# A change to a kernel

A Trainium2 kernel in raw Bass. Each change is traced through the code before it is run; then its result is given, and at the end why.

## The inputs

From the reference program:

~~~python
D_MODEL = 1024
BATCH = 1
SEQ = 512
DEPTH = 2
MLA_HEADS = 8
MLA_Q_LORA = 256
MLA_KV_LORA = 128
MLA_NOPE = 64
MLA_ROPE = 32
MLA_V = 64
SWA_HEADS = 8
SWA_KV_HEADS = 2
SWA_HEAD_DIM = 64
SWA_WINDOW = 128
SB_HEADS = 8
SB_HEAD_DIM = 64
D_FF = 4 * D_MODEL
BLOCK = 128
ROPE_THETA = 10000.0
EPS = 1e-6
N_BRANCHES = 3
MIX_A = MLA_HEADS * MLA_V
MIX_B = SWA_HEADS * SWA_HEAD_DIM
MIX_C = SB_HEADS * SB_HEAD_DIM
SPLIT_SIZES = (
    MLA_Q_LORA, MLA_KV_LORA, MLA_ROPE,
    SWA_HEADS * SWA_HEAD_DIM, SWA_KV_HEADS * SWA_HEAD_DIM, SWA_KV_HEADS * SWA_HEAD_DIM,
    SB_HEADS * SB_HEAD_DIM, SB_HEADS * SB_HEAD_DIM, SB_HEADS * SB_HEAD_DIM,
    N_BRANCHES * D_MODEL,
)
IN_WIDTH = sum(SPLIT_SIZES)
SPLIT_POINTS = [int(v) for v in np.cumsum(SPLIT_SIZES)[:-1]]
kernel_name = "hybrid_mla_swa_sinks_stickbreak_gated"
_drawn_inputs = setup_inputs
def setup_inputs(seed: int = 0) -> dict:
    key = jax.random.key(seed)
    ks = jax.random.split(key, 24)
    f32 = jnp.float32
    def dense(k, fan_in, fan_out):
        return jax.random.normal(k, (DEPTH, fan_in, fan_out), f32) * fan_in ** -0.5
    def gain(k, n):
        return 1.0 + 0.05 * jax.random.normal(k, (DEPTH, n), f32)
    x = jax.random.normal(ks[0], (BATCH, SEQ, D_MODEL), f32)
    start = jax.random.randint(ks[1], (BATCH, 1), 0, 1024, dtype=jnp.int32)
    positions = start + jnp.arange(SEQ, dtype=jnp.int32)[None, :]
    return {
        "x": x,
        "positions": positions,
        "g_mix_pre": gain(ks[2], D_MODEL),
        "w_in": dense(ks[3], D_MODEL, IN_WIDTH),
        "b_gate": 0.02 * jax.random.normal(ks[4], (DEPTH, N_BRANCHES * D_MODEL), f32),
        "g_q_lat": gain(ks[5], MLA_Q_LORA),
        "g_kv_lat": gain(ks[6], MLA_KV_LORA),
        "w_uq": dense(ks[7], MLA_Q_LORA, MLA_HEADS * (MLA_NOPE + MLA_ROPE)),
        "w_ukv": dense(ks[8], MLA_KV_LORA, MLA_HEADS * (MLA_NOPE + MLA_V)),
        "swa_sinks": 0.5 * jax.random.normal(ks[9], (DEPTH, SWA_HEADS), f32),
        "w_o_mla": dense(ks[10], MIX_A, D_MODEL),
        "w_o_swa": dense(ks[11], MIX_B, D_MODEL),
        "w_o_sb": dense(ks[12], MIX_C, D_MODEL),
        "w_out": dense(ks[13], D_MODEL, D_MODEL),
        "g_mix_post": gain(ks[14], D_MODEL),
        "g_mlp_pre": gain(ks[15], D_MODEL),
        "w_up": dense(ks[16], D_MODEL, D_FF),
        "w_down": dense(ks[17], D_FF, D_MODEL),
        "g_mlp_post": gain(ks[18], D_MODEL),
    }
def setup_inputs(seed=0):
    import zlib
    import numpy as np
    out = dict(_drawn_inputs(seed))
    spreads = {}
    factors = {'b_gate': 7.508, 'g_q_lat': 5.988, 'g_kv_lat': 3.084, 'swa_sinks': 7.632}
    for name, (base, spread) in spreads.items():
        noise = np.random.default_rng([zlib.crc32(name.encode()), seed]).standard_normal(out[name].shape)
        drawn = base * np.exp(spread * noise) if base else spread * noise
        out[name] = __import__('jax').numpy.asarray(drawn.astype(out[name].dtype))
    for name, factor in factors.items():
        out[name] = (out[name] * factor).astype(out[name].dtype)
    return out
~~~

## The kernel

This version passes the check below. Parts that the changes do not touch are left out, as marked.

~~~python
from contextlib import ExitStack
import concourse.bass as bass
import numpy as np
from concourse import mybir
ALU = mybir.AluOpType
ACT = mybir.ActivationFunctionType
F32 = mybir.dt.float32
F32R = mybir.dt.float32r
I32 = mybir.dt.int32
P = 128
DEPTH, D, SEQ = 2, 1024, 512
HEADS, HEAD = 8, 64
ROPE_DIM, Q_LORA, KV_LORA = 32, 256, 128
# ... lines 14 to 20 left out
PAIRS = HEADS // 2
# ... lines 22 to 71 left out
TILES = len(T)
C = {}
for _, _chunk in ORDER:
    if _chunk and _chunk not in C:
        C[_chunk] = len(C)
CHUNKS = len(C)
# ... lines 78 to 81 left out
for gc in range(3, DEPTH * CHUNKS):
    if gc not in SIDE_CHUNKS:
        FETCHED.append(gc)
    if gc + KT // 2 in SIDE_CHUNKS:
        FETCHED.append(gc + KT // 2)
IN_RING = [gc for gc in range(DEPTH * CHUNKS) if gc not in SIDE_CHUNKS]
RING_AT = {gc: n for n, gc in enumerate(IN_RING)}
# ... lines 89 to 92 left out
FIRST = [(0, 1), (1, 2), (2, 4), (4, 6), (6, 8)]
FIRST_AT = [a for a, _ in FIRST]
APART = [("mla_k", 0)] + [("mla_v", j) for j in range(NB - 1)]
# ... lines 96 to 106 stand in the diff
    for _ in range(3):
        e = 2.0 ** (7 - np.floor(np.log2(left)))
        part = np.floor(left * e) / e
        parts.append(float(part))
        left -= part
    return parts + [float(left)]
# ... lines 113 to 118 stand in the diff
SUMMED_AT = (0, SQUARES - 2, SQUARES - 2 + KT)
SUM_OF = {(POST, 0): 3, (POST, 1): 4, (MPRE, 0): 5, (MPOST, 0): 6, (MPOST, 1): 7}
SUMS_PRIOR = (0, 5, 6)
assert WINDOW == P, "a block sees itself and the one before it"
class Signal:
    def __init__(self, sem, per, now):
        self.sem, self.per, self.now = sem, per, now
    def __call__(self, n):
        return self.sem, self.per * self.now[0] + n
def trunk(nc, A_x, A_pos, A_w, A_vec, A_const, A_first, out):
    x_spill = nc.dram_tensor("x_spill", (P, KT, SEQ), F32).ap()
    now = [0]
    with ExitStack() as ctx:
        at = [nc.sbuf_base + (-nc.sbuf_base) % LINE]
        def place(name, shape, dt, offset=None):
            size = int(np.prod(shape[1:])) * 4
            if offset is None:
                offset = at[0]
                at[0] += size + (-size) % LINE
# ... lines 138 to 144 stand in the diff
        at[0] += -at[0] % ROW
        h_hi, h_lo = (place(n, [P, KT, SEQ], F32R) for n in ("h_hi", "h_lo"))
        ring = at[0]
        raw = place("raw", [P, RING, CH], F32)
# ... lines 149 to 155 stand in the diff
            col = (now[0] if layer is None else layer) * VECS + i
            return vec_all[rows, col:col + 1]
        def less_b(i):
            col = now[0] * KT + i
            return b_less[:, col:col + 1]
        r1 = at[0]
        at[0] += 49152
        o_hi = [place("o_hi0", [P, PAIRS, SEQ], F32R, r1)]
        o_lo = [place("o_lo0", [P, PAIRS, SEQ], F32R, r1 + 8192)]
        side_raw = place("side_raw", [P, 2, CH], F32, r1 + 8192)
        side_lo = place("side_lo", [P, 2, CH], F32R, r1 + 8192)
        side_hi = place("side_hi", [P, 2, CH], F32R, r1 + 24576)
        mix = place("mix", [P, KT, SEQ], F32, r1 + 32768)
        u_hi = [place("u_hi0", [P, KT, SEQ], F32R, r1)]
# ... lines 170 to 200 left out
        sp_hi = place("sp_hi", [P, CAUSAL_COLS], F32R, r2 + 24576)
        sp_lo = place("sp_lo", [P, CAUSAL_COLS], F32R, r2 + 24576 + 5120)
# ... lines 203 to 210 left out
        cst_f = place("cst_f", [P, N_CONST], F32, r1)
# ... lines 212 to 218 left out
        fb = [place("fb0", [P, CAUSAL_COLS], F32, r3), place("fb1", [P, CAUSAL_COLS], F32, r3 + 15360)]
# ... lines 220 to 238 left out
        cf = place("cf", [P, 3, SEQ], F32, r1 + 16384)
        ra = place("ra", [P, SEQ], F32, r1 + 16384 + 6144)
        rb = place("rb", [P, SEQ], F32, r1 + 16384 + 8192)
# ... lines 242 to 249 stand in the diff
        mqf = place("mqf", [P, SEQ], F32, r1 + 16384 + 14336)
        bank = [ctx.enter_context(nc.psum_tensor(f"bank{i}", [P, SEQ], F32)) for i in range(8)]
        proj, score = bank[0:2], bank[2:5]
# ... lines 253 to 255 left out
        stick = [[(bank[2], 0), (bank[3], 0), (bank[4], 0)], [(bank[5], 0), (bank[7], 0), (bank[4], 256)]]
        STICK_COLS = (512, 512, 256)
# ... lines 258 to 264 left out
        const_set = sem("const_set")
# ... lines 266 to 272 left out
        def signal(name, per):
            return Signal(sem(name), per, now)
        whi = signal("w_hi_ready", CHUNKS)
        wlo = signal("w_lo_ready", CHUNKS)
        full = signal("tile_full", TILES)
# ... lines 278 to 317 left out
        rpo_h = signal("rope_out_hi", 5)
        rpo_l = signal("rope_out_lo", 5)
        wv_h = signal("swa_v_hi", 1)
# ... lines 321 to 327 stand in the diff
        mx_all = signal("max_all", 16)
        p_exp = signal("p_exp", 40)
        p_h = signal("p_hi_ready", 24)
# ... lines 331 to 341 left out
        z_max = signal("z_max", 24)
        z_mask = signal("z_mask", 32)
        sp_h = signal("sp_hi_ready", 8)
        sp_l = signal("sp_lo_ready", 8)
        later_sum = signal("later_sum", 24)
        later_h = signal("later_hi_ready", 8)
# ... lines 348 to 353 stand in the diff
        sbo_l = signal("sb_o_lo", 4)
        mix_add = signal("mix_add", 16)
        mix_gate = signal("mix_gate", 8)
# ... lines 357 to 421 left out
        def stick_in_hi(p, i):
            return sb0_hi[:, i, :] if p == 0 and i < 2 else sb_hi[p % 2][:, i, :]
        def stick_in_lo(p, i):
            return sb0_lo[:, i, :] if p == 0 and i < 2 else sb_lo[p % 2][:, i, :]
        with nc.Block() as block:
            @block.sync
            def _(sp):
# ... lines 429 to 462 left out
            def _(pe):
                def three(o, pairs, start=True, last=True, mm=None):
                    n = len(pairs)
                    for i, ((a, al), (b, bl)) in enumerate(pairs):
                        for j, (s, m) in enumerate(((a, b), (a, bl), (al, b))):
                            mm = pe.matmul(o, s, m, start=start and i == 0 and j == 0,
                                           stop=last and i == n - 1 and j == 2, skip_group_check=True)
                    return mm
                def add(o, stationary, moving):
                    return pe.matmul(o, stationary, moving, start=False, stop=True, skip_group_check=True)
                def column_sums(to, parts):
                    for i, part in enumerate(parts):
                        mm = pe.matmul(to[:, :], cst[:, ONE, :].bitcast(F32), part, start=i == 0, stop=i + 1 == len(parts))
# ... lines 476 to 491 left out
                def keep_warm(n):
                    for _ in range(n):
                        pe.matmul(bank[2][:, :], cst[:, ONE, :], cst[:, 0:4, :], start=True, stop=True,
                                  skip_group_check=True)
# ... lines 496 to 498 left out
                def weight(c, i):
# ... lines 500 to 502 left out
                    gc, rows = now[0] * CHUNKS + c, slice(i * P, (i + 1) * P)
                    return (chunk_in(gc, w_hi, side_hi)[:, rows], chunk_in(gc, w_lo, side_lo)[:, rows])
                def tile(name, hi, lo, ready=None, halfway=None, cols=ALL):
# ... lines 506 to 508 left out
                    for t in range(KT):
# ... lines 510 to 513 left out
                        mm = three(tile_bank(name)[:, cols], [(weight(c, t), (hi[:, t, cols], lo[:, t, cols]))],
# ... lines 515 to 520 left out
                def three_halves(names, ready, j):
                    def piece(name, t, h):
                        cols = HALVES[h]
                        return three(tile_bank(name)[:, cols],
                                     [(weight(C[name], t), (h_hi[:, t, cols], h_lo[:, t, cols]))],
                                     start=t == 0 and h == 0, last=t == KT - 1)
# ... lines 527 to 529 left out
                    for h in range(2):
                        for t in range(KT):
                            pe.wait_ge(*hlo(ready + KT * h + t + 1))
                            for name in names:
                                mm = piece(name, t, h)
# ... lines 535 to 541 left out
                def three_tiles(names):
                    for t in range(KT):
# ... lines 544 to 546 left out
                        for name in names:
                            mm = three(tile_bank(name)[:, :], [(weight(C[name], t), (h_hi[:, t, :], h_lo[:, t, :]))],
# ... lines 549 to 551 left out
                def turn(name, of_name, src):
                    pe.wait_ge(*freed(of_name))
                    take_bank(name)
                    for j in range(NB):
                        tok = slice(j * P, (j + 1) * P)
                        mm = pe.matmul(tile_bank(name)[:, tok], src[:, tok], cst[:, IDENT, :].bitcast(F32), start=j == 0,
# ... lines 558 to 565 left out
                def causal_mask(to, off, b, mask):
                    if b == 1:
                        return add(to[:, off:off + SEQ].rearrange("p (j q) -> p j q", q=P)[:, 0:NB:NB - 1, :],
                                   cst[:, IDENT, :], cst[:, mask:mask + 1, :].broadcast_to([P, 2, P]))
                    return add(to[:, off:off + P], cst[:, IDENT, :], cst[:, mask, :])
                def scores(pieces, banks, keys, queries):
                    for n, (j, q0, w, b, col) in enumerate(pieces):
                        to, off = banks[b]
# ... lines 574 to 576 left out
                def less_biggest(n, pieces, banks, biggest_):
                    pe.wait_ge(*mx_all(n + 1))
                    for i, (j, q0, w, b, col) in enumerate(pieces):
                        mm = add(banks[b][:, col:col + w], cst[:, NEG_PART, :], biggest_[:, q0:q0 + w])
# ... lines 581 to 588 left out
                def values(n, pieces, vals):
# ... lines 590 to 592 left out
                    for i, (j, q0, w, b, col) in enumerate(pieces):
# ... lines 594 to 599 left out
                        mm = three(pv_bank[:, q0:q0 + w], [(vals(j), probs)], start=i == 0)
                    mm.then_inc(pv_full.sem, 1)
                def mla_q(h):
# ... lines 603 to 606 left out
                    three(tile_bank(("mla_q", h))[:, :], [(weight(c, t), (cqn_hi[:, t, :], cqn_lo[:, t, :]))
                                                          for t in range(2)]).then_inc(full.sem, 1)
                    if h % 2 == 0:
# ... lines 610 to 613 left out
                        three(k_bank(h)[:, :], [(weight(c, 2), (ckn_hi[:, :], ckn_lo[:, :]))])\
                            .then_inc(full.sem, 1)
                def mla_v(j):
# ... lines 617 to 621 left out
                    three(v_bank(j)[:, :], [((ckn_hi[:, tok], ckn_lo[:, tok]),
                                             (w_hi[:, s, 0:SEQ], w_lo[:, s, 0:SEQ]))]).then_inc(full.sem, 1)
# ... lines 624 to 647 left out
                def band_scores(t):
                    pe.wait_ge(*rpo_l(t + 2))
                    pe.wait_ge(*p_exp(banks_of(HEADS + 2 * t)))
                    for n, (j, q0, w, b, col) in enumerate(BANDED):
                        for i in range(3):
                            for r in range(2):
                                rows = slice(HEAD * r, HEAD * (r + 1))
                                pe.matmul(band[r][b][:, col:col + w], (wk_lo if i == 2 else wk_hi)[rows, j * P:(j + 1) * P],
                                          (wq_lo if i == 1 else wq_hi)[rows, t, q0:q0 + w], start=col == 0 and i == 0,
                                          stop=i == 2, skip_group_check=True)
                        if n % 2:
                            both = cst[:, MASK_CAUSAL:MASK_PREV + 1, :].rearrange("p a c -> p (a c)")
                            for r in range(2):
                                if b == 0:
                                    mm = add(band[r][0][:, :].rearrange("p (a c) -> p a c", a=2), cst[:, IDENT, :],
                                             both.unsqueeze(1).broadcast_to([P, 2, 2 * P]))
                                else:
                                    add(band[r][1][:, 0:2 * P], cst[:, IDENT, :], both)
                                    mm = add(band[r][1][:, 2 * P:3 * P], cst[:, IDENT, :], cst[:, MASK_CAUSAL, :])
                            mm.then_inc(score_full.sem, 2)
                def stick_scores(p):
                    pe.wait_ge(*sbl(2 * p + 2))
                    if p:
# ... lines 671 to 719 stand in the diff
                    pe.wait_ge(*p_l(n + 1))
                    pe.wait_ge(*pv_free(n))
                    for i, (j, q0, w, b, col) in enumerate(CAUSAL):
                        s = slice(b * SEQ + col, b * SEQ + col + w)
                        for part in (p_hi, p_lo):
                            mm = pe.matmul(pv_bank[:, q0:q0 + w], v[:, j, h % 2, :], part[:, s],
                                           start=i == 0 and part is p_hi, stop=part is p_lo, skip_group_check=True)
                    mm.then_inc(pv_full.sem, 1)
# ... lines 728 to 742 left out
                pe.matmul(bank[2][:, :], cst[:, ONE, :], cst[:, 0:4, :], start=True, stop=True,
                          skip_group_check=True).then_inc(warmed, 1)
# ... lines 745 to 811 left out
                            tile(("stick", p + 1, 0), h_hi, h_lo)
                            tile(("stick", p + 1, 1), h_hi, h_lo)
# ... lines 814 to 858 left out
            def _(act):
# ... lines 860 to 900 left out
                def soft_out(n):
                    to, rows = dn[0:HEAD, :], slice(HEAD, P)
                    if n < HEADS:
                        if n % 2:
                            to, rows = dn[HEAD:P, :], slice(0, HEAD)
# ... lines 906 to 917 left out
                def sink_exp(n):
# ... lines 919 to 921 left out
                    act.activation(dn[HEAD:P, :], bmxr[n % 2][HEAD:P, :].bitcast(F32), ACT.Exp, scale=-1.0,
                                   bias=vec(V_SINK + head, slice(HEAD, P))).then_inc(sink_e.sem, 1)
                def out_hi(n):
                    b, q = n // 2 // PAIRS, n // 2 % PAIRS
                    act.wait_ge(*pv_free(n + 1))
                    act.activation(o_hi[b][:, q, :], of[:, :], ACT.Copy).then_inc(o_h.sem, 1)
                def soft_exp(n):
                    if n < HEADS:
                        to, banks, widths, scale = s_f, score, STICK_COLS, float((HEAD + ROPE_DIM) ** -0.5)
                    else:
                        to, banks, widths, scale = bs_f[n % 2], band[n % 2], (SEQ, BANDED_COLS - SEQ), 1.0
# ... lines 933 to 938 left out
                def soft_hi(n, src, dst):
# ... lines 940 to 942 left out
                    act.activation(dst, src, ACT.Copy).then_inc(p_h.sem, 1)
                def mla_q(h):
                    act.wait_ge(*mq_f(h + 1))
                    act.activation(mq_hi[:, h % 2, :], mqf[:, :], ACT.Copy).then_inc(mq_h.sem, 1)
                    if h % 2 == 0:
                        tile_ready(("mla_k", h))
                        for s in range(2):
                            act.activation(mk_hi[0:HEAD, s, :], k_bank(h)[HEAD * s:HEAD * (s + 1), :],
                                           ACT.Copy).then_inc(mk_h.sem, 1)
# ... lines 952 to 957 left out
                def rope(n, name, scale):
# ... lines 959 to 961 left out
                    act.activation(rp_hi[:, :], tile_bank(name)[:, :], ACT.Copy, scale=scale).then_inc(rp_h.sem, 1)
                def rope_out(n, dst):
                    act.wait_ge(*rp_sum(n + 1))
                    act.activation(dst, ra[:, :], ACT.Copy).then_inc(rpo_h.sem, 1)
                def stick_in(p, i):
# ... lines 967 to 976 left out
                    act.activation(stick_in_hi(p, i), src, ACT.Copy).then_inc(sbh.sem, 1)
                def stick_ln(h):
                    b = fb[h % 2][:, :]
                    act.wait_ge(*z_exp(h + 1))
                    act.activation(b, b, ACT.Ln, bias=1.0).then_inc(z_ln.sem, 1)
                def stick_exp(h):
                    b = fb[h % 2][:, :]
                    act.wait_ge(*z_min(3 * h + 3))
                    act.activation(b, b, ACT.Exp).then_inc(z_exp.sem, 1)
                def stick_hi(h):
                    act.wait_ge(*z_mask(4 * h + 4))
                    if h > 0:
# ... lines 989 to 995 stand in the diff
                        act.wait_ge(*tail_full(3 * h + b + 1))
                        src, off = stick[h % 2][b]
                        act.activation(fb[h % 2][:, b * SEQ:b * SEQ + w], src[:, off:off + w], ACT.Exp)\
# ... lines 999 to 1004 stand in the diff
                    act.wait_ge(*pv_full(2 * HEADS + h + 1))
                    if h > 1:
                        act.wait_ge(*sbo_l(h // 2))
                    act.activation(ra[HEAD * (h % 2):HEAD * (h % 2 + 1), :], pv_bank[0:HEAD, :], ACT.Copy)                       .then_inc(sbo_part.sem, 1)
                def stick_out(p):
                    act.wait_ge(*sbo(2 * p + 2))
                    act.activation(o_hi[0][:, p, :], ra[:, :], ACT.Copy).then_inc(sbo_h.sem, 1)
                def gate_soft(t):
                    to = mix[:, t, :]
                    act.wait_ge(*freed(("gate", 0, t)))
                    act.activation(to, to, ACT.Exp, scale=-1.0, bias=less_b(t)).then_inc(gate_step.sem, 1)
# ... lines 1016 to 1018 left out
                    act.activation(to, to, ACT.Exp, scale=-1.0).then_inc(mix_gate.sem, 1)
# ... lines 1020 to 1022 left out
                def mix_high(t):
                    act.wait_ge(*mix_add(KT + t + 1))
                    act.activation(mix_hi[:, t, :], mix[:, t, :], ACT.Copy).then_inc(mix_h.sem, 1)
# ... lines 1026 to 1057 left out
                def first_high(i):
                    act.wait_ge(first_loaded[i], 16)
                    act.activation(first(w_hi, i), first(raw, i), ACT.Copy).then_inc(first_hi, 1)
# ... lines 1061 to 1079 left out
                act.sem_inc(whi.sem, 3)
                x_square(KT - 1)
                split(3)
# ... lines 1083 to 1091 stand in the diff
                for now[0] in range(DEPTH):
                    for i in range(3):
                        tile_ready(("latent", i))
                        act.activation(cf[:, i, :], tile_bank(("latent", i))[:, :], ACT.Copy)\
# ... lines 1096 to 1109 left out
                    for i, to in enumerate((cqn_hi[:, 0, :], cqn_hi[:, 1, :], ckn_hi[:, :])):
                        act.wait_ge(*hf_set(i + 1))
                        act.activation(to, hf[:, i, :], ACT.Copy).then_inc(lat_h.sem, 1)
                    act.wait_ge(*kr_sum(1))
                    for s in range(2):
                        act.activation(mk_hi[HEAD:P, s, :], ra[HEAD:P, :], ACT.Copy).then_inc(kr_hi.sem, 1)
                    mla_q(0)
                    act.wait_ge(*kr_lo(1))
                    act.activation(mk_lo[HEAD:P, 1, :], mk_lo[HEAD:P, 0, :], ACT.Copy).then_inc(kr_lo.sem, 1)
# ... lines 1119 to 1321 left out
            def _(dve):
# ... lines 1323 to 1451 left out
                def soft_out(n):
                    dve.wait_ge(*den_inv(2 * n + 2))
                    rows = slice(HEAD * (n % 2), HEAD * (n % 2 + 1))
# ... lines 1455 to 1473 left out
                def mla_qk(h):
# ... lines 1475 to 1477 left out
                    if h % 2 == 0:
                        keys = k_bank(h)
                        dve.wait_ge(*mk_h(h + 1))
                        dve.tensor_tensor(mk_lo[0:HEAD, 0, :], keys[0:HEAD, :], mk_hi[0:HEAD, 0, :].bitcast(F32),
                                          ALU.subtract).then_inc(mk_l.sem, 1)
                        dve.wait_ge(*mk_h(h + 2))
                        dve.tensor_tensor(mk_lo[0:HEAD, 1, :], keys[HEAD:P, :], mk_hi[0:HEAD, 1, :].bitcast(F32),
                                          ALU.subtract).then_inc(k_freed(h)[0], 1)
# ... lines 1486 to 1497 left out
                def rope_in(n, name, scale):
# ... lines 1499 to 1510 left out
                    dve.scalar_tensor_tensor(out=ra[:, :], in0=tile_bank(name)[:, :], scalar=scale, in1=cos_r,
                                             op0=ALU.mult, op1=ALU.mult).then_inc(free_of(name), 1)
                def rope_turn(n, name, dst, hi):
# ... lines 1514 to 1516 left out
                    dve.tensor_tensor(rb[:, :], rot_bank[:, :], sin_r, ALU.mult).then_inc(rot_used.sem, 1)
                    dve.wait_ge(*rot_used(n + 1))
                    dve.wait_ge(*freed(name))
                    dve.tensor_tensor(ra[:, :], ra[:, :], rb[:, :], ALU.add).then_inc(rp_sum.sem, 1)
                    dve.wait_ge(*rpo_h(n + 1))
                    dve.tensor_tensor(dst, ra[:, :], hi.bitcast(F32), ALU.subtract).then_inc(rpo_l.sem, 1)
# ... lines 1523 to 1525 left out
                def band_den(n):
                    dve.wait_ge(*pv_full(HEADS + n + 1))
                    dve.wait_ge(*sink_e(n + 1))
                    dve.tensor_tensor(dn[HEAD:P, :], pv_bank[HEAD:P, :], dn[HEAD:P, :], ALU.add).then_inc(den.sem, 1)
# ... lines 1530 to 1537 left out
                def stick_scaled(p, i):
                    if p or i:
                        dve.wait_ge(*sbl(2 * p + i))
                    scaled(("stick", p, i), tmp[:, :], 0.125 if i == 0 else 1.0)
                def stick_in_low(p, i):
                    dve.wait_ge(*sbh(sb_in(p, i)))
                    dve.tensor_tensor(stick_in_lo(p, i), tmp[:, :], stick_in_hi(p, i).bitcast(F32), ALU.subtract)\
                       .then_inc(sbl.sem, 1)
                def stick_v_low(p):
                    name, v = ("stick", p, 2), sb_v[p % 2]
                    dve.wait_ge(*sbh(sb_in(p, 2)))
                    dve.tensor_tensor(v[:, :, :, HEAD:P], tile_bank(name)[:, :].rearrange("p (j r d) -> p j r d", j=NB, r=2),
# ... lines 1550 to 1556 stand in the diff
                                dve.wait_ge(*sink_e(HEADS - 1 + h))
                        src, off = stick[h % 2][b]
                        dve.tensor_scalar(fb[h % 2][:, b * SEQ:b * SEQ + w], src[:, off:off + w], 40.0, None, ALU.min)\
                           .then_inc(z_min.sem, 1)
                def stick_max(h):
                    dve.wait_ge(*z_ln(h + 1))
                    for b, w in enumerate(STICK_COLS):
                        src, off = stick[h % 2][b]
                        to = fb[h % 2][:, b * SEQ:b * SEQ + w]
                        dve.tensor_tensor(to, src[:, off:off + w], to, ALU.max).then_inc(z_max.sem, 1)
                def stick_lo(h):
                    b = fb[h % 2]
# ... lines 1569 to 1587 stand in the diff
                    dve.tensor_tensor(ra[rows, :], pv_bank[HEAD:P, :], ra[rows, :], ALU.add).then_inc(sbo.sem, 1)
                    dve.wait_ge(*sbo(h + 1))
                    dve.sem_inc(pv_free.sem, 1)
                def stick_out(p):
                    dve.wait_ge(*sbo_h(p + 1))
                    dve.tensor_tensor(o_lo[0][:, p, :], ra[:, :], o_hi[0][:, p, :].bitcast(F32), ALU.subtract)\
# ... lines 1594 to 1598 left out
                def gated(b, t):
# ... lines 1600 to 1606 left out
                    dve.tensor_tensor(g, tile_bank(name)[:, :], g, ALU.mult).then_inc(free_of(name), 1)
# ... lines 1608 to 1611 left out
                def up(g):
                    for t in range(KT):
# ... lines 1614 to 1616 left out
                        if g == 1 and t == 4:
                            norm_refine(MPRE)
                            dve.tensor_tensor(rsq[:, :], rstd[:, :], rstd[:, :], ALU.mult).then_inc(rsq_set.sem, 1)
                        if g == GROUPS - 1:
# ... lines 1621 to 1623 left out
                            dve.scalar_tensor_tensor(out=relu[:, n % 2, :], in0=tile_bank(name)[:, :], scalar=0.0,
                                                     in1=rstd[:, :], op0=ALU.max, op1=ALU.mult).then_inc(free_of(name), 1)
# ... lines 1626 to 1632 left out
                        dve.tensor_tensor(u_lo[g % 2][:, t, :], usq[:, n % 2, :], u_hi[g % 2][:, t, :].bitcast(F32),
                                          ALU.subtract).then_inc(u_l.sem, 1)
                        if g == 0:
                            gather(MPRE, t)
                def down(g):
                    for t in range(KT):
# ... lines 1639 to 1647 left out
                        if g == GROUPS - 2:
                            dve.wait_ge(*freed(name))
                            dve.wait_ge(*rsq_set(1))
                            dve.tensor_tensor(y[:, t, :], y[:, t, :], rsq[:, :], ALU.mult).then_inc(y_rsq.sem, 1)
# ... lines 1652 to 1704 left out
                for now[0] in range(DEPTH):
# ... lines 1706 to 1815 left out
                    dve.tensor_tensor(wv_lo[:, :, :, 0:HEAD],
                                      tile_bank(("swa_v",))[:, :].rearrange("p (j v d) -> p j v d", j=NB, v=2),
                                      wv_hi[:, :, :, 0:HEAD].bitcast(F32), ALU.subtract).then_inc(free_of(("swa_v",)), 1)
# ... lines 1819 to 1852 left out
                    for p in range(PAIRS):
# ... lines 1854 to 1876 left out
                        if more:
                            stick_in_low(p + 1, 0)
                            split(C["stick", p + 1, 1] + 2)
# ... lines 1880 to 1883 left out
                        else:
                            split(C["gate", 2, 1] + 2)
                            gate_in(2, 1)
# ... lines 1887 to 1892 stand in the diff
                        if more:
                            split(C["stick_vt", p + 1] + 2)
                            scaled(("stick_vt", p + 1), vt_at(p + 1))
# ... lines 1896 to 1901 stand in the diff
                        gate_in(1, 2 * p)
                        if more:
                            stick_v_low(p + 1)
# ... lines 1905 to 1912 left out
                    stick_out(PAIRS - 1)
# ... lines 1914 to 1989 left out
            def _(pool):
# ... lines 1991 to 1998 left out
                def mix_in(b, t):
                    pool.wait_ge(*freed(("o", b, t)))
                    if b == 1:
                        pool.wait_ge(*freed(("o", 0, t)))
                    else:
                        pool.wait_ge(*mix_add(t + 1))
                    pool.tensor_tensor(mix[:, t, :], mix[:, t, :], gated_at(b, t), ALU.add).then_inc(mix_add.sem, 1)
                for now[0] in range(DEPTH):
# ... lines 2007 to 2018 left out
                    pool.wait_ge(*shift(banks_of(HEADS)))
                    pool.memset(wv_hi[:, :, :, HEAD:P].bitcast(F32), 1.0).then_inc(wv_ones.sem, 1)
# ... lines 2021 to 2033 stand in the diff
                    mix_in(1, KT - 1)
                    for t in range(KT):
                        mix_in(2, t)
def constants():
# ... lines 2038 to 2044 stand in the diff
    row = np.arange(P)
    full, part = inv(HEAD)[row % (HEAD // 2)], inv(ROPE_DIM)[row % (ROPE_DIM // 2)]
    sign_full = np.where(row % HEAD < HEAD // 2, -1.0, 1.0)
    sign_part = np.where(row % ROPE_DIM < ROPE_DIM // 2, -1.0, 1.0)
    q, one, zero = 0.25, np.ones(P), np.zeros(P)
    upper = row >= 3 * ROPE_DIM
    trig = [(full, q * one, one), (full, zero, sign_full),
            (part, np.where(upper, 0, q), np.where(upper, sign_part, 1.0)),
            (part, zero, sign_part)]
    cols = [v for f, ph, s in trig for v in (f, ph * 2 * np.pi, zero, s)]
    return const, np.stack(cols, axis=1).astype(np.float32)
# ... lines 2056 to 2125 left out
~~~

## The check

Each version is built for the chip and then run in the instruction-level simulator with its race detector on. The run must end, and the outputs must be finite and agree with the reference within bounds. A version can fail by a data race, a semaphore race, a deadlock, NaN or inf, wrong values, a read of memory that it has not written, or a refusal by the build. The simulator fills memory that was never written with NaN and refuses most reads of bytes that still belong to an earlier tile. The race detector takes semaphore waits and drains, with what follows from them, as order. Queue order serves between TensorE's matmuls and transposes, except in the row-tile case below; on another engine it does not order a compute instruction's write after an earlier compute instruction's read, whatever the distance. It also counts as data races, when nothing orders them, two engines on one PSUM bank and 32-partition quadrant, reads included; two matmuls from different row tiles of one tiling mode into one bank and quadrant; and two Pool instructions in which different Q7 cores both read or both write the same 16 partitions, the cores being counted from each operand's start partition. A wait on an engine's compute instruction covers its earlier compute instructions. Most reads of SBUF or PSUM bytes last written under another tensor's name are refused, padding included.

## Change 1, to the kernel above

~~~diff
--- before.py
+++ after.py
@@ -96,11 +96,12 @@
 G = {tile: k for k, tile in enumerate(tile for tile in T if tile not in SIDE + LAST_HALF + APART)}
 V_PRE, V_GATE, V_Q, V_KV, V_POST, V_MPRE, V_MPOST, V_SINK = 0, 8, 32, 34, 35, 43, 51, 59
 VECS = V_SINK + HEADS
-IDENT, SWAP, NEG_TRI, NEG_ONE, ONE, MASK_CAUSAL, MASK_PREV, MASK_STRICT, NEG_PART, TRI01 = range(10)
-N_CONST = 10 * P
+IDENT, SWAP, NEG_TRI, NEG_ONE, ONE, MASK_CAUSAL, MASK_PREV, NEG_PART, TRI_MOST = range(9)
+N_CONST = 9 * P
 TRIG = 4 * 4
 PI_BELOW = 3.1415925
 BIG = 1e30
+MOST = 2.0 ** 127
 TWO_PI = float(2 * np.pi)
 def pi_parts():
     left, parts = 2 * np.pi, []
@@ -113,6 +114,18 @@
 CAUSAL = [(0, 0, 512, 0, 0), (1, 128, 384, 1, 0), (3, 384, 128, 1, 384), (2, 256, 256, 2, 0)]
 BANDED = [(0, 0, 256, 0, 0), (1, 128, 256, 0, 256), (2, 256, 256, 1, 0), (3, 384, 128, 1, 256)]
 CAUSAL_COLS, BANDED_COLS = 1280, 896
+DIAGONAL = (0, 512, 896, 1024)
+def side_by_side():
+    placed = []
+    for r, pieces in enumerate(((0, 1, 2, 3), (3, 0, 1, 2))):
+        col = 0
+        for n in pieces:
+            for i in range(3):
+                placed.append((col, r, n, i))
+                col += CAUSAL[n][2]
+    return [(r, n, i) for _, r, n, i in sorted(placed)]
+STICK_ORDER = side_by_side()
+STICK_STARTS = [(0, 0, 0), (0, 1, 0), (1, 3, 0), (1, 0, 0), (1, 1, 0)]
 POST, MPRE, MPOST = range(3)
 SQUARES = 2 * KT - HALF
 SQUARED_AT = (0, SQUARES, SQUARES + KT)
@@ -138,7 +151,7 @@
             return nc.alloc_sbuf_tensor_at(name, shape, dt, offset=offset)
         def sem(name):
             return ctx.enter_context(nc.semaphore(name))
-        tri01 = place("tri01", [P, P], F32)
+        tri_most, tri01 = (place(n, [P, P], F32) for n in ("tri_most", "tri01"))
         vec_all = place("vec_all", [P, DEPTH * VECS + TRIG], F32)
         trig = vec_all[:, DEPTH * VECS:DEPTH * VECS + TRIG]
         b_less = place("b_less", [P, DEPTH * KT], F32)
@@ -149,7 +162,7 @@
         w_lo = place("w_lo", [P, RING, CH], F32R, ring)
         w_hi = place("w_hi", [P, RING, CH], F32R)
         tab = place("tab", [P, 4, SEQ], F32)
-        cst = place("cst", [P, 9, P], F32R)
+        cst = place("cst", [P, 8, P], F32R)
         rstd_x = place("rstd_x", [P, SEQ], F32)
         tmp = place("tmp", [P, SEQ], F32)
         def vec(i, rows=slice(0, P), layer=None):
@@ -242,8 +255,7 @@
         rp_hi = place("rp_hi", [P, SEQ], F32R, r1 + 16384 + 10240)
         rp_lo = place("rp_lo", [P, SEQ], F32R, r1 + 16384 + 12288)
         later_f = place("later_f", [P, 768], F32, r1 + 24576)
-        later_hi = place("later_hi", [P, 640], F32R, r1 + 24576 + 3072)
-        later_lo = place("later_lo", [P, 640], F32R, r1 + 24576 + 5632)
+        later = place("later", [P, 768], F32R, r1 + 24576 + 3072)
         tables = [place(f"tt{i}", [P, SEQ], F32, r1 + 16384 + (10240, 12288, 2048)[i]) for i in range(3)]
         cos_r, sin_r = cf[:, 1, :], cf[:, 2, :]
         COS, SIN, QPE = (tab[:, i, :] for i in range(3))
@@ -321,7 +333,7 @@
         wv_ones = signal("swa_v_ones", 2)
         sbh = signal("sb_in_hi", 12)
         sbl = signal("sb_in_lo", 8)
-        score_full = signal("score_full", 60)
+        score_full = signal("score_full", 56)
         shared_half = signal("shared_half", 4)
         shift = signal("score_shifted", 40)
         mx_step = signal("max_step", 64)
@@ -348,6 +360,7 @@
         later_l = signal("later_lo_ready", 8)
         tail_full = signal("tail_full", 24)
         a_exp = signal("a_exp", 24)
+        a_mask = signal("a_masked", 16)
         sbo_part = signal("sb_o_part", 8)
         sbo = signal("sb_o_set", 8)
         sbo_h = signal("sb_o_hi", 4)
@@ -671,49 +684,42 @@
                         pe.wait_ge(*a_exp(6 * p))
                     else:
                         pe.wait_ge(*p_exp(banks_of(2 * HEADS)))
-                    def piece(n, rows_of):
+                    def one(r, n, i):
                         j, q0, w, b, col = CAUSAL[n]
-                        key, query = slice(j * P, (j + 1) * P), slice(q0, q0 + w)
-                        for i in range(3):
-                            for r in rows_of:
-                                rows = slice(HEAD * r, HEAD * (r + 1))
-                                to, off = stick[r][b]
-                                a = (stick_in_lo if i == 2 else stick_in_hi)(p, 1)[rows, key]
-                                m = (stick_in_lo if i == 1 else stick_in_hi)(p, 0)[rows, query]
-                                mm = pe.matmul(to[:, off + col:off + col + w], a, m, start=off + col == 0 and i == 0,
-                                               stop=i == 2, skip_group_check=True)
-                        return mm
-                    piece(0, (0, 1)).then_inc(score_full.sem, 2)
-                    piece(1, (0, 1))
-                    piece(2, (0, 1)).then_inc(score_full.sem, 2)
-                    piece(3, (0,)).then_inc(shared_half.sem, 1)
-                    pe.wait_ge(*shared_half(p + 1))
-                    piece(3, (1,)).then_inc(score_full.sem, 1)
+                        rows = slice(HEAD * r, HEAD * (r + 1))
+                        to, off = stick[r][b]
+                        a = (stick_in_lo if i == 2 else stick_in_hi)(p, 1)[rows, j * P:(j + 1) * P]
+                        m = (stick_in_lo if i == 1 else stick_in_hi)(p, 0)[rows, q0:q0 + w]
+                        return pe.matmul(to[:, off + col:off + col + w], a, m, start=(r, n, i) in STICK_STARTS,
+                                         stop=i == 2, skip_group_check=True)
+                    for r, n, i in STICK_ORDER:
+                        if (r, n, i) == (0, 3, 0):
+                            pe.wait_ge(*shared_half(p + 1))
+                        mm = one(r, n, i)
+                        if (r, n, i) == (1, 3, 2):
+                            mm.then_inc(shared_half.sem, 1)
+                        elif i == 2 and (r, n) in ((0, 0), (0, 2), (0, 3), (1, 2)):
+                            mm.then_inc(score_full.sem, 1)
                 def stick_tail(h):
-                    def less(b, col, w, matrix, hi, lo):
+                    def less(b, col, w, matrix, part):
                         to, off = stick[h % 2][b]
-                        add(to[:, off + col:off + col + w], cst[:, matrix, :], hi)
-                        add(to[:, off + col:off + col + w], cst[:, matrix, :], lo)
+                        return add(to[:, off + col:off + col + w], cst[:, matrix, :], part)
                     def own(n):
                         j, q0, w, b, col = CAUSAL[n]
                         s = slice(b * SEQ + col, b * SEQ + col + w)
-                        less(b, col, w, NEG_TRI, sp_hi[:, s], sp_lo[:, s])
-                    def masked(b):
-                        causal_mask(*stick[h % 2][b], b, MASK_STRICT).then_inc(tail_full.sem, 1)
+                        less(b, col, w, NEG_TRI, sp_hi[:, s])
+                        less(b, col, w, NEG_TRI, sp_lo[:, s])
                     pe.wait_ge(*sp_l(h + 1))
                     own(0)
                     own(1)
                     own(2)
                     pe.wait_ge(*later_l(h + 1))
-                    less(0, P, 3 * P, NEG_ONE, later_hi[:, 0:3 * P], later_lo[:, 0:3 * P])
-                    masked(0)
-                    less(1, P, 2 * P, NEG_ONE, later_hi[:, 3 * P:5 * P], later_lo[:, 3 * P:5 * P])
-                    masked(1)
+                    less(0, P, 3 * P, NEG_ONE, later[:, 0:3 * P]).then_inc(tail_full.sem, 1)
+                    less(1, P, 2 * P, NEG_ONE, later[:, 4 * P:6 * P]).then_inc(tail_full.sem, 1)
                     if h % 2:
                         pe.wait_ge(*a_exp(3 * h))
                     own(3)
-                    less(2, P, P, NEG_ONE, sp_hi[:, 7 * P:8 * P], sp_lo[:, 7 * P:8 * P])
-                    masked(2)
+                    less(2, P, P, NEG_ONE, later[:, 3 * P:4 * P]).then_inc(tail_full.sem, 1)
                 def stick_values(h):
                     n, v = 2 * HEADS + h, sb_v[h // 2 % 2]
                     pe.wait_ge(*freed(("stick", h // 2, 2)))
@@ -989,7 +995,7 @@
                         act.wait_ge(*tail_full(3 * h))
                     act.activation(sp_hi[:, :], fb[h % 2][:, :], ACT.Copy).then_inc(sp_h.sem, 1)
                     act.wait_ge(*later_sum(3 * h + 3))
-                    act.activation(later_hi[:, :], later_f[:, 0:5 * P], ACT.Copy).then_inc(later_h.sem, 1)
+                    act.activation(later[0:HEAD, :], later_f[0:HEAD, :], ACT.Copy).then_inc(later_h.sem, 1)
                 def stick_probs(h):
                     act.wait_ge(*sp_l(h + 1))
                     for b, w in enumerate(STICK_COLS):
@@ -999,6 +1005,7 @@
                            .then_inc(a_exp.sem, 1)
                 def stick_probs_hi(h):
                     act.wait_ge(*a_exp(3 * h + 3))
+                    act.wait_ge(*a_mask(2 * h + 2))
                     act.wait_ge(*pv_full(2 * HEADS + h))
                     act.activation(p_hi[:, :], fb[h % 2][:, :], ACT.Copy).then_inc(p_h.sem, 1)
                 def stick_part(h):
@@ -1083,9 +1090,11 @@
                 table_sin(1, tab[:, 3, :], 3, slice(HEAD, P))
                 act.wait_ge(const_loaded, 16)
                 act.wait_ge(warmed, 1)
-                act.activation(cst[:, :, :], cst_f[:, 0:9 * P].rearrange("p (a c) -> p a c", a=9), ACT.Copy)\
+                act.activation(cst[:, :, :], cst_f[:, 0:8 * P].rearrange("p (a c) -> p a c", a=8), ACT.Copy)\
                    .then_inc(const_set, 1)
-                act.activation(tri01[:, :], cst_f[:, TRI01 * P:(TRI01 + 1) * P], ACT.Copy).then_inc(const_set, 1)
+                act.activation(tri_most[:, :], cst_f[:, TRI_MOST * P:(TRI_MOST + 1) * P], ACT.Copy).then_inc(const_set, 1)
+                act.activation(tri01[:, :], cst_f[:, TRI_MOST * P:(TRI_MOST + 1) * P], ACT.Copy, scale=1.0 / MOST)\
+                    .then_inc(const_set, 1)
                 table_sin(2, QPE, 2, slice(HEAD, P))
                 table_sin(2, tab[:, 3, :], 2, slice(0, HEAD))
                 act.preload_act_table_set(LN_EXP)
@@ -1550,7 +1559,7 @@
                                       v[:, :, :, 0:HEAD].bitcast(F32), ALU.subtract).then_inc(free_of(name), 1)
                 def stick_min(h):
                     for b, w in enumerate(STICK_COLS):
-                        dve.wait_ge(*score_full(5 * HEADS + 5 * (h // 2) + (2, 4, 5)[b]))
+                        dve.wait_ge(*score_full(5 * HEADS + 4 * (h // 2) + (4 if h % 2 else (1, 2, 4)[b])))
                         if b == 0:
                             dve.wait_ge(*p_l(2 * HEADS + max(h - 1, 0)))
                             if h < 2:
@@ -1569,19 +1578,28 @@
                     dve.wait_ge(*z_mask(4 * h + 4))
                     if h:
                         dve.wait_ge(*later_l(h))
-                    dve.tensor_copy(later_f[:, :].rearrange("p (a c) -> p a c", a=2)[:, :, 0:P],
-                                    b[:, 2 * P:10 * P].rearrange("p (a c) -> p a c", a=2)[:, :, 2 * P:3 * P])\
+                    low, high = slice(0, HEAD), slice(HEAD, P)
+                    dve.tensor_tensor(later_f[low, :], b[low, 4 * P:10 * P], b[high, 4 * P:10 * P], ALU.add)\
                        .then_inc(later_sum.sem, 1)
-                    dve.tensor_tensor(later_f[:, 4 * P:5 * P], b[:, 9 * P:10 * P], b[:, 7 * P:8 * P], ALU.add)\
-                       .then_inc(later_sum.sem, 1)
+                    dve.wait_ge(*later_sum(3 * h + 1))
+                    dve.tensor_tensor(later_f[low, 5 * P:6 * P], later_f[low, 5 * P:6 * P], later_f[low, 3 * P:4 * P],
+                                      ALU.add).then_inc(later_sum.sem, 1)
                     dve.wait_ge(*later_sum(3 * h + 2))
-                    dve.tensor_tensor(later_f[:, P:3 * P], b[:, 5 * P:7 * P], later_f[:, 3 * P:5 * P], ALU.add)\
+                    dve.tensor_tensor(later_f[low, P:3 * P], later_f[low, P:3 * P], later_f[low, 4 * P:6 * P], ALU.add)\
                        .then_inc(later_sum.sem, 1)
                     dve.wait_ge(*sp_h(h + 1))
                     dve.tensor_tensor(sp_lo[:, :], b[:, :], sp_hi[:, :].bitcast(F32), ALU.subtract).then_inc(sp_l.sem, 1)
                     dve.wait_ge(*later_h(h + 1))
-                    dve.tensor_tensor(later_lo[:, :], later_f[:, 0:5 * P], later_hi[:, :].bitcast(F32), ALU.subtract)\
+                    dve.tensor_tensor(later[high, :], later_f[low, :], later[low, :].bitcast(F32), ALU.subtract)\
                        .then_inc(later_l.sem, 1)
+                def stick_masked(h):
+                    b = fb[h % 2]
+                    dve.wait_ge(const_set, 3)
+                    dve.wait_ge(*a_exp(3 * h + 3))
+                    most = tri_most[:, :].unsqueeze(1).broadcast_to([P, 2, P])
+                    for two in (b[:, 0:2 * SEQ].rearrange("p (a c) -> p a c", a=2)[:, :, 0:P],
+                                b[:, 7 * P:9 * P].rearrange("p (a c) -> p a c", a=2)):
+                        dve.tensor_tensor(two, two, most, ALU.min).then_inc(a_mask.sem, 1)
                 def stick_sum(h):
                     rows = slice(HEAD * (h % 2), HEAD * (h % 2 + 1))
                     dve.wait_ge(*sbo_part(h + 1))
@@ -1887,6 +1905,7 @@
                         stick_lo(h + 1)
                         if p:
                             stick_out(p - 1)
+                        stick_masked(h)
                         if more:
                             stick_in_low(p + 1, 1)
                         probs_lo(2 * HEADS + h, fb[0][:, :], p_hi[:, :], p_lo[:, :])
@@ -1896,6 +1915,7 @@
                         else:
                             split(C["gate", 2, 2] + 2)
                             gate_in(2, 2)
+                        stick_masked(h + 1)
                         stick_sum(h)
                         probs_lo(2 * HEADS + h + 1, fb[1][:, :], p_hi[:, :], p_lo[:, :])
                         split(C["gate", 1, 2 * p] + 2)
@@ -2021,13 +2041,13 @@
                     pool.memset(wv_lo[:, :, :, HEAD:P].bitcast(F32), 0.0).then_inc(wv_ones.sem, 1)
                     for n in range(HEADS, 2 * HEADS):
                         band_maximum(n)
+                    pool.wait_ge(const_set, 3)
                     for h in range(HEADS):
                         if h > 1 and h % 2 == 0:
                             mix_in(1, h - 2)
                             mix_in(1, h - 1)
-                        pool.wait_ge(const_set, 2)
                         pool.wait_ge(*z_max(3 * h + 3))
-                        for off in (0, 512, 896, 1024):
+                        for off in DIAGONAL:
                             to = fb[h % 2][:, off:off + P]
                             pool.tensor_tensor(to, to, tri01[:, :], ALU.mult).then_inc(z_mask.sem, 1)
                     mix_in(1, KT - 2)
@@ -2038,7 +2058,7 @@
     p, c = np.arange(P)[:, None], np.arange(P)[None, :]
     swap = np.where(p % HEAD < HEAD // 2, p + HEAD // 2, p - HEAD // 2)
     mats = [p == c, swap == c, -(p >= c).astype(np.float32), -np.ones((P, P)), np.ones((P, P)),
-            -BIG * (p > c), -BIG * (p <= c), -BIG * (p >= c), np.full((P, P), -1.0 / P), p < c]
+            -BIG * (p > c), -BIG * (p <= c), np.full((P, P), -1.0 / P), MOST * (p < c)]
     const = np.concatenate([np.asarray(m, np.float32) for m in mats], axis=1)
     def inv(d):
         return (1.0 / (np.float32(THETA) ** (np.arange(0, d, 2, dtype=np.float32) / np.float32(d)))).astype(np.float32)
~~~

### Trace

1. Hunks in order.
 - Constants: MASK_STRICT goes, TRI01 becomes TRI_MOST = 8, N_CONST = 9·128, MOST = 2^127.
 - DIAGONAL, `side_by_side`, STICK_ORDER and STICK_STARTS are new.
 - `tri_most` is placed (512 B a partition) and `cst` shrinks from 9 to 8 matrices (512 B less).
 - `later_hi`/`later_lo` become `later` [128, 768], at r1+24576+3072.
 - `score_full` goes from 60 to 56 per layer; `a_mask` is new, 16 per layer.
 - PE: stick scores are reordered; the tail uses one `later` matmul and no strict mask.
 - ACT: `later` low half; `stick_probs_hi` waits on `a_mask`; three `const_set` increments.
 - DVE: `stick_min` counts, `stick_lo` sums, `stick_masked`.
 - Pool: the `const_set` wait moves and rises to 3.
 - `constants()`: nine matrices.

2. Constants. `mats` lists p==c, swap, NEG_TRI, NEG_ONE, ONE, causal, prev, -1/P and MOST·(p<c): indices 0 to 8, matching `range(9)`. `cst` takes 0..7, so NEG_PART = 7 is inside. `cst_f` has 9·128 columns, and `tri_most` and `tri01` both read 8·128 to 9·128. 2^127 is a finite fp32, and 2^127·2^-127 = 1 exactly. The fixed places total the same: +512 − 512. `keep_warm` uses `cst[:, 0:4, :]`, which is unchanged. `MASK_CAUSAL:MASK_PREV + 1` still names 5 and 6.

3. `later`: 768·4 = 3072 B from r1+27648 to r1+30720. The old pair ran from 27648 to 30208+2560 = 32768−0 relative to r1 (24576+5632+2560 = 32768). The new span lies inside the old one and below `mix` at r1+32768. `side_hi` at r1+24576 overlapped the old pair too. Rows 0..63 are written by ACT and 64..127 by DVE, all 768 columns, before PE reads them.

4. Is the folded sum right? `later_f[low] = b[low, 4P:10P] + b[high, 4P:10P]`. The blocks of `b`: cols 0..511 are key 0, queries 0..3; 512..895 are key 1, queries 1..3; 896..1023 are key 3, query 3; 1024..1279 are key 2, queries 2,3. In units of P from 4: index 0 = k1q1, 1 = k1q2, 2 = k1q3, 3 = k3q3, 4 = k2q2, 5 = k2q3.
 Second op: index 5 += index 3, giving k2q3+k3q3. Third: indices 1,2 += 4,5, giving k1q2+k2q2 and k1q3+k2q3+k3q3.
 For key 0, queries 1..3: `later[:, 0:3P]` = k1q1; k1q2+k2q2; all three. Correct. For key 1, queries 2,3: `later[:, 4P:6P]` = k2q2; k2q3+k3q3. Correct. For key 2, query 3: `later[:, 3P:4P]` = k3q3. Correct; bank 2, col P is k2q3.
 The contraction over 128 rows of NEG_ONE now adds the hi rows 0..63 and the lo rows 64..127, which is the total of the folded sum. This closes on arithmetic.

5. Are the partition offsets legal? `b[low]` and `b[high]` are two SBUF inputs in quadrants 0 and 2. The Trainium skill's Vector engine page says the compiler back end compares the start partitions of the SBUF inputs of `tensor_tensor` and refuses with NCC_IBIR297 when they differ. Does another line show the same form surviving? `later[high] = later_f[low] − later[low]` has both inputs at 0 and output at 64. `stick_sum` has one PSUM input and one SBUF. `soft_out` is partly left out. `keys[HEAD:P]` is PSUM. No printed line of the passing code has two SBUF inputs at different starts.

6. The first `stick_lo` op therefore stands as `dve.tensor_tensor(later_f[low, :], b[low, 4 * P:10 * P], b[high, 4 * P:10 * P], ALU.add)`, in0 at partition 0 and in1 at partition 64, both fp32 in `fb`. The same skill page also names it an "A" instruction, which can hang with a later DVE instruction whose second SBUF read shares a quadrant; the following op waits on `later_sum(3h+1)`, which orders it after A. So the hang clause is closed by that wait, while the refusal clause depends only on the operands. It holds on every schedule.

7. Scores. For r=0 the order is pieces 0,1,2,3, with columns 0, 1536, 2688, 3456; for r=1 it is 3,0,1,2, with 0, 384, 1920, 3072. Sorted, (0,0,0) is first, then (1,3,0); r=1's piece 3 ends at 256 (+128), before r=0's piece 3 at 3456. The wait on `shared_half(p+1)` precedes (0,3,0), and the increment sits on (1,3,2): not a deadlock.
 Bank 4 is shared: piece CAUSAL[3] is (2,256,256,2,0), so r=1 writes bank 4 at 256 and r=0 writes it at 0. `start` for bank 4 is only (1,3,0), clearing the bits of its quadrants; r=0's (0,3,0) has start False onto clear bits and overwrites. Good. Bank 3: (0,1,0) is CAUSAL[1] at col 0, starts; CAUSAL[2] at col 384 follows. Bank 7: (1,1,0) starts. Banks 2 and 5 start at (0,0,0) and (1,0,0).
 Row tiles: r=0 uses rows 0..63 and r=1 rows 64..127; only bank 4 is common, and `shared_half` orders it.

8. Counts. Increments per p: (0,0), (0,2), (1,2), (0,3), four; 40+16 = 56. Order of i=2 ends: (0,0) starts at 1024, (0,2) at 2944, (1,2) at 3328, (0,3) at 3968. `stick_min` for even h waits 1, 2, 4; odd waits 4. Even b=1 at 2 covers pieces 1 and 2 of r=0. All agree.

9. Masks. `a_mask`: 2 per head, 16 per layer; `stick_probs_hi(h)` waits 2h+2. The two `stick_masked` views cover columns 0 and 512, then 896 and 1024: the diagonals. min(x, 0) gives 0 where masked, min(x, 2^127) leaves x. `a_exp(3h+3)` precedes, and `probs_lo` follows `p_h`, hence follows `a_mask`. Its inputs `b` and `tri_most` both start at partition 0.

10. `tail_full`: three per head, on both later matmuls and the last; ACT's `stick_probs` still waits 3h+b+1. For b=0 the increment follows own(0); for b=1 it follows own(1) and own(2). Same-queue TensorE order covers those. `sp_hi` reuse waits `tail_full(3h)`.

11. `later` reuse: ACT writes head h+1's low rows after `later_sum(3h+6)`, and its `tail_full(3h+3)` wait for that head (inside `stick_hi`) covers PE's reads. DVE's high-row write comes after `later_h`. `later_f` is rewritten after `later_l(h)`. No race is found.

12. Weighing: the arithmetic, counters, bank sharing and masks all close. The one exposed place is the two-SBUF-input add with starts 0 and 64. The skill page states that such a `tensor_tensor` is refused by the back end, and nothing in the printed code moves either operand to the other's quadrant. A build that applies the rule stops before any run; one that does not would meet the wait on `later_sum(3h+1)`, and the rest would run through. The forecast is a refusal by the build.

Verdict before the run: the build refuses it (chance of passing: 22 in 100).

### Result

The version passed the check.

## Why change 1 passed

A near version was refused by the build:

~~~text
AssertionError: tensor_tensor on nc.gpsimd: min with in0 dt.float32, in1 dt.float32 and out dt.float32 has no Pool-engine datapath: with a floating-point out the Pool engine runs only pow, or add, subtract and mult on floating-point inputs (neuron-cc: NCC_IBIR766 "the Pool engine only supports pow/add/subtract/mult for float TensorTensor", or NCC_IXCG966 / NCC_IXCG083 when in0 is a 32- or 64-bit integer); use nc.vector.tensor_tensor
  line 2136, in kernel: trunk(nc, *args, out)
  line 1997, in trunk: @block.gpsimd
  line 2041, in _: pool.tensor_tensor(to, to, tri_big[:, :], ALU.min).then_inc(z_mask.sem, 1)
~~~

From that version to this one (the hunks that bear on the fault; one other is left out):

~~~diff
--- before.py
+++ after.py
@@ -97,10 +97,10 @@
 V_PRE, V_GATE, V_Q, V_KV, V_POST, V_MPRE, V_MPOST, V_SINK = 0, 8, 32, 34, 35, 43, 51, 59
 VECS = V_SINK + HEADS
-IDENT, SWAP, NEG_TRI, NEG_ONE, ONE, MASK_CAUSAL, MASK_PREV, NEG_PART, TRI_BIG = range(9)
+IDENT, SWAP, NEG_TRI, NEG_ONE, ONE, MASK_CAUSAL, MASK_PREV, NEG_PART, TRI_MOST = range(9)
 N_CONST = 9 * P
 TRIG = 4 * 4
 PI_BELOW = 3.1415925
 BIG = 1e30
-MOST = float(np.finfo(np.float32).max)
+MOST = 2.0 ** 127
 TWO_PI = float(2 * np.pi)
 def pi_parts():
@@ -152,5 +152,5 @@
         def sem(name):
             return ctx.enter_context(nc.semaphore(name))
-        tri_big = place("tri_big", [P, P], F32)
+        tri_most, tri01 = (place(n, [P, P], F32) for n in ("tri_most", "tri01"))
         vec_all = place("vec_all", [P, DEPTH * VECS + TRIG], F32)
         trig = vec_all[:, DEPTH * VECS:DEPTH * VECS + TRIG]
@@ -361,5 +361,5 @@
         tail_full = signal("tail_full", 24)
         a_exp = signal("a_exp", 24)
-        a_mask = signal("a_masked", 32)
+        a_mask = signal("a_masked", 16)
         sbo_part = signal("sb_o_part", 8)
         sbo = signal("sb_o_set", 8)
@@ -1006,5 +1006,5 @@
                 def stick_probs_hi(h):
                     act.wait_ge(*a_exp(3 * h + 3))
-                    act.wait_ge(*a_mask(4 * h + 4))
+                    act.wait_ge(*a_mask(2 * h + 2))
                     act.wait_ge(*pv_full(2 * HEADS + h))
                     act.activation(p_hi[:, :], fb[h % 2][:, :], ACT.Copy).then_inc(p_h.sem, 1)
@@ -1093,5 +1093,7 @@
                 act.activation(cst[:, :, :], cst_f[:, 0:8 * P].rearrange("p (a c) -> p a c", a=8), ACT.Copy)\
                    .then_inc(const_set, 1)
-                act.activation(tri_big[:, :], cst_f[:, TRI_BIG * P:(TRI_BIG + 1) * P], ACT.Copy).then_inc(const_set, 1)
+                act.activation(tri_most[:, :], cst_f[:, TRI_MOST * P:(TRI_MOST + 1) * P], ACT.Copy).then_inc(const_set, 1)
+                act.activation(tri01[:, :], cst_f[:, TRI_MOST * P:(TRI_MOST + 1) * P], ACT.Copy, scale=1.0 / MOST)\
+                    .then_inc(const_set, 1)
                 table_sin(2, QPE, 2, slice(HEAD, P))
                 table_sin(2, tab[:, 3, :], 2, slice(0, HEAD))
@@ -1591,4 +1593,12 @@
                     dve.tensor_tensor(later[high, :], later_f[low, :], later[low, :].bitcast(F32), ALU.subtract)\
                        .then_inc(later_l.sem, 1)
+                def stick_masked(h):
+                    b = fb[h % 2]
+                    dve.wait_ge(const_set, 3)
+                    dve.wait_ge(*a_exp(3 * h + 3))
+                    most = tri_most[:, :].unsqueeze(1).broadcast_to([P, 2, P])
+                    for two in (b[:, 0:2 * SEQ].rearrange("p (a c) -> p a c", a=2)[:, :, 0:P],
+                                b[:, 7 * P:9 * P].rearrange("p (a c) -> p a c", a=2)):
+                        dve.tensor_tensor(two, two, most, ALU.min).then_inc(a_mask.sem, 1)
                 def stick_sum(h):
                     rows = slice(HEAD * (h % 2), HEAD * (h % 2 + 1))
@@ -1896,4 +1906,5 @@
                         if p:
                             stick_out(p - 1)
+                        stick_masked(h)
                         if more:
                             stick_in_low(p + 1, 1)
@@ -1905,4 +1916,5 @@
                             split(C["gate", 2, 2] + 2)
                             gate_in(2, 2)
+                        stick_masked(h + 1)
                         stick_sum(h)
                         probs_lo(2 * HEADS + h + 1, fb[1][:, :], p_hi[:, :], p_lo[:, :])
@@ -2030,19 +2042,13 @@
                     for n in range(HEADS, 2 * HEADS):
                         band_maximum(n)
-                    pool.wait_ge(const_set, 2)
-                    for p in range(PAIRS):
-                        if p:
-                            mix_in(1, 2 * p - 2)
-                            mix_in(1, 2 * p - 1)
-                        for h in (2 * p, 2 * p + 1):
-                            pool.wait_ge(*z_max(3 * h + 3))
-                            for off in DIAGONAL:
-                                to = fb[h % 2][:, off:off + P]
-                                pool.tensor_tensor(to, to, tri_big[:, :], ALU.min).then_inc(z_mask.sem, 1)
-                        for h in (2 * p, 2 * p + 1):
-                            for off in DIAGONAL:
-                                pool.wait_ge(*a_exp(3 * h + off // SEQ + 1))
-                                to = fb[h % 2][:, off:off + P]
-                                pool.tensor_tensor(to, to, tri_big[:, :], ALU.min).then_inc(a_mask.sem, 1)
+                    pool.wait_ge(const_set, 3)
+                    for h in range(HEADS):
+                        if h > 1 and h % 2 == 0:
+                            mix_in(1, h - 2)
+                            mix_in(1, h - 1)
+                        pool.wait_ge(*z_max(3 * h + 3))
+                        for off in DIAGONAL:
+                            to = fb[h % 2][:, off:off + P]
+                            pool.tensor_tensor(to, to, tri01[:, :], ALU.mult).then_inc(z_mask.sem, 1)
                     mix_in(1, KT - 2)
                     mix_in(1, KT - 1)
~~~

The passing kernel masks the stick heads in two places, and each operation has to suit its engine. The near version asked for `pool.tensor_tensor(to, to, tri_big[:, :], ALU.min)`. Its message states the deciding rule: with a floating-point out, Pool runs only pow, or add, subtract and mult on floating-point inputs. The assertion names the `z_mask` line; the `a_mask` line there used the same operation, but the build had already stopped, so that one is not run.

Here Pool runs `pool.tensor_tensor(to, to, tri01[:, :], ALU.mult)`, which is allowed, and the `min` moves to `dve.tensor_tensor(two, two, most, ALU.min)`. The two masks come from one matrix: `scale=1.0 / MOST` with `MOST = 2.0 ** 127` gives exactly 0 or 1 in `tri01`. Zeroed softplus entries add nothing to the sums.

After the exponential, the removed strict mask's job is done by `min` against 0, so a masked entry becomes 0; unmasked entries are at or below the cap of 2^127.

Order is kept by `dve.wait_ge(*a_exp(3 * h + 3))` before the `min`, by `act.wait_ge(*a_mask(2 * h + 2))` before `p_hi` is written, and by `const_set` at 3 on both readers. Two increments per head over 8 heads make the declared 16.

On a chip. No chip run of this version is shown, and a pass in the simulator leaves that open.

The trace in hindsight. Steps 5 and 6 went wrong, and step 12 and the verdict with them. They took the Vector engine page's NCC_IBIR297 refusal as one that this check applies to `b[low, 4 * P:10 * P], b[high, 4 * P:10 * P]`, starts 0 and 64. The build let it through, so this check did not apply that refusal here. By the page's model the hang is closed for the next Vector operation, which waits on `later_sum(3 * h + 1)`.

Steps 7 and 8 miscounted `side_by_side`, using 128 for the width of piece 3 and 256 for piece 2 in places. From the `CAUSAL` widths 512, 384, 128, 256, r=0 starts at 0, 1536, 2688, 3072 and r=1 at 0, 768, 2304, 3456 for pieces 3, 0, 1, 2. The marked i=2 matmuls start at 1024, 2944, 3584, 3712, so (0, 3) precedes (1, 2). The waits 1, 2, 4 still hold.

No step needed to ask whether Pool may run `mult`: that line stands unchanged in the kernel before change 1, which passes the check. Step 9 did close the masks.

To carry over. When a mask moves between engines, check each engine's permitted elementwise operations first: by the message, Pool's `tensor_tensor` with a float out takes mult but not min. A refusal that a skill page ascribes to the compiler back end is not thereby shown to be one that this check makes.
